# A change to a kernel

A Trainium2 kernel in raw Bass. Each change is traced through the code before it is run; then its result is given, and at the end why.

## The inputs

From the reference program:

~~~python
D_MODEL = 1024
BATCH = 1
SEQ = 512
DEPTH = 1
LRU_WIDTH = D_MODEL // 2
LRU_BLOCKS = 8
LRU_BLOCK = LRU_WIDTH // LRU_BLOCKS
CONV_WIDTH = 4
LRU_C = 8.0
NSA_HEADS = 8
HEAD_DIM = 64
NSA_WIDTH = NSA_HEADS * HEAD_DIM
NSA_KV_HEADS = 2
NSA_GROUP = NSA_HEADS // NSA_KV_HEADS
KV_WIDTH = NSA_KV_HEADS * HEAD_DIM
N_BRANCH = 3
CMP_STRIDE = 16
CMP_BLOCK = 2 * CMP_STRIDE
CMP_HIDDEN = 256
SEL_BLOCK = 64
SEL_TOPK = 16
WINDOW = 512
Q_BLOCK = 128
SEL_Q_CHUNK = 16
MIX_WIDTH = LRU_WIDTH + NSA_WIDTH
IN_SPLITS = (LRU_WIDTH, LRU_WIDTH, NSA_WIDTH, KV_WIDTH, KV_WIDTH, KV_WIDTH, KV_WIDTH, KV_WIDTH, KV_WIDTH, N_BRANCH * NSA_HEADS, NSA_WIDTH)
IN_WIDTH = sum(IN_SPLITS)
ATTN_SCALE = HEAD_DIM ** -0.5
NEG_INF = -1e30
FORCE = 1e6
EPS = 1e-6
kernel_name = 'hymba_rglru_nsa_alibi_adaln_block'
~~~

The reference program's inputs, by name, type and shape:

~~~text
x: float32 [1, 512, 1024]
c: float32 [1, 1024]
w_ada: float32 [1, 1024, 3072]
b_ada: float32 [1, 3072]
norm_g: float32 [1, 1024]
w_in: float32 [1, 1024, 2840]
conv_w: float32 [1, 4, 512]
conv_b: float32 [1, 512]
w_rg_a: float32 [1, 8, 64, 64]
b_rg_a: float32 [1, 512]
w_rg_x: float32 [1, 8, 64, 64]
b_rg_x: float32 [1, 512]
lru_lambda: float32 [1, 512]
cmp_pos_k: float32 [1, 32, 64]
cmp_w1_k: float32 [1, 2048, 256]
cmp_w2_k: float32 [1, 256, 64]
cmp_pos_v: float32 [1, 32, 64]
cmp_w1_v: float32 [1, 2048, 256]
cmp_w2_v: float32 [1, 256, 64]
g_q: float32 [1, 64]
g_k_cmp: float32 [1, 64]
g_k_slc: float32 [1, 64]
g_k_win: float32 [1, 64]
g_out_lru: float32 [1, 512]
g_out_nsa: float32 [1, 512]
w_out: float32 [1, 1024, 1024]
~~~

## The kernel

This version passes the check below. Parts that the changes do not touch are left out, as marked.

~~~python
import concourse.bass as bass
from concourse import mybir
ALU = mybir.AluOpType
ACT = mybir.ActivationFunctionType
AX = mybir.AxisListType
F32 = mybir.dt.float32
F32R = mybir.dt.float32r
I32 = mybir.dt.int32
P = 128
S = 512
D = 1024
T = S // P
KC = D // P
LRU = 512
CT = LRU // P
H = 8
KV = 2
G = H // KV
HD = 64
TAPS = 4
LRU_C = 8.0
CW = 32
NCMP = 31
MASKED = -1e30
EPS = 1e-6
SCALE = HD ** -0.5
# ... lines 27 to 31 left out
NG = 24
R_CW, R_CB, R_BA, R_BX, R_LAM, R_GL, R_GN, ROWS = 0, 4, 5, 6, 7, 8, 9, 10
Q_GQ, Q_GS, Q_GW, Q_GC, Q_POSK, Q_POSV, QROWS = 0, 1, 2, 3, 4, 20, 36
PIECES = ([("in", C_XLRU, 512, k) for k in (0, 4)] + [("in", C_KCMP, 256, 0)]
          + [("in", c, 512, k) for c in (C_KSLC, C_Q, C_ZNSA, C_ZLRU) for k in (0, 4)]
          + [("out", 512 * half, 512, ct) for ct in (0, 4) for half in (0, 1)])
# ... lines 38 to 44 stand in the diff
def build(nc, x, c, w_ada, b_ada, norm_g, w_in, conv_w, conv_b, w_rg_a, b_rg_a, w_rg_x, b_rg_x, lru_lambda,
          cmp_pos_k, cmp_w1_k, cmp_w2_k, cmp_pos_v, cmp_w1_v, cmp_w2_v, g_q, g_k_cmp, g_k_slc, g_k_win,
          g_out_lru, g_out_nsa, w_out, out):
    x, out = x[0], out[0]
# ... lines 49 to 64 left out
    w_hi = [sb(f"w_hi{n}", [P, 2048], r_hl + 16384 * n, F32R) for n in range(HL)]
    w_lo = [sb(f"w_lo{n}", [P, 2048], r_hl + 16384 * n + 8192, F32R) for n in range(HL)]
# ... lines 67 to 77 left out
    lru_c = sb("lru_c", [P, CT, S], r_x2)
# ... lines 79 to 84 left out
    k_st = sb("k_st", [P, 2, KV, 2, S], r_kt, F32R)
# ... lines 86 to 91 left out
    w24 = sb("w24", [P, KC, NG], r_qs + 4096)
    w24_hi = sb("w24_hi", [P, KC, NG], r_qs + 4864, F32R)
    w24_lo = sb("w24_lo", [P, KC, NG], r_qs + 5632, F32R)
    sc_sb = [sb(f"sc_sb{n}", [P, S], at) for n, at in enumerate((r_sb, r_sb + 2048, r_bc + 2048))]
    gacc = sb("gacc", [P, D], r_gb)
# ... lines 97 to 127 left out
    ident, ones = small("ident", [P, P]), small("ones", [P, P])
# ... lines 129 to 133 left out
    c_col, c_t, c_silu = start_small("c_col", [P, KC]), start_small("c_t", [P, KC]), small("c_silu", [P, KC])
# ... lines 135 to 137 left out
    hb, sp, n4sp, p4sp, gl_half = small("hb", [P, 2, CT]), small("sp", [P, CT]), small("n4sp", [P, CT]), small("p4sp", [P, CT]), small("gl_half", [P, CT])
# ... lines 139 to 147 left out
    ps = nc.alloc_psum_tensor("ps", [P, 8, 512], F32)
    names = {}
    def sem(name):
        names[name] = nc.alloc_semaphore(name)
        return names[name]
    rows_in, c_in, small_in, w24_in, bd_in, w2_in, bg_in, w1_in, xres_in, stored = [sem(n) for n in (
        "rows_in", "c_in", "small_in", "w24_in", "bd_in", "w2_in", "bg_in", "w1_in", "xres_in", "stored")]
# ... lines 155 to 170 stand in the diff
        "kc_ready", "vc_ready", "kv_sq", "k_sum", "q_sum", "kn_ready", "v_hi", "v_ready", "kt_mm", "k_hi", "k_lo", "k_ready", "q_sq",
        "qn_ready", "gate_mm", "gate_bc")]
    (bias_d, bias_h, bias_s, bias_ready, qt_mm, q_hi, q_st_ready, cs_mm, cs_sub, cs_biased, cp_ready, ct_mm, cpt_ready, cpv_mm, o_init,
     scores_done, biased, probs, pt_done, pt_hi_done, pt_lo_done, pv_done, o_scaled, o_added,
     zn_tanh, zn_ready, n_sq, y_ready, yt_mm, yn_hi_done, yn_ready, out_mm, out_gated, out_added, part_mm, part_ready, res_added,
     pchain, dchain, achain) = [sem(n) for n in (
# ... lines 177 to 179 left out
        "yn_ready", "out_mm", "out_gated", "out_added", "part_mm", "part_ready", "res_added", "pchain", "dchain", "achain")]
    def bank(b):
        return ps[:, b, :]
    def z_wait(eng, g):
        if g % T == T - 1:
            eng.wait_ge(piece_done, PZN + 2 * (g // T + 1))
        else:
            eng.wait_ge(z_done, (T - 1) * (g // T) + g % T + 1)
# ... lines 188 to 191 left out
    def item_wait(eng, it):
        n = ITEM_OF[it]
        eng.wait_ge(raw_in[n % RAW], 16 * (n // RAW + 1))
    def raw_of(it):
        return raw[ITEM_OF[it] % RAW]
# ... lines 197 to 200 left out
    def row_loads(sp):
        sp.dma_start(rows_a[R_CW:R_CW + TAPS, :], conv_w[0]).then_inc(rows_in, 16)
        for r, v in ((R_CB, conv_b), (R_BA, b_rg_a), (R_BX, b_rg_x), (R_LAM, lru_lambda), (R_GL, g_out_lru), (R_GN, g_out_nsa)):
            sp.dma_start(rows_a[r:r + 1, :], v).then_inc(rows_in, 16)
        for r, v in ((Q_GQ, g_q), (Q_GS, g_k_slc), (Q_GW, g_k_win), (Q_GC, g_k_cmp)):
            sp.dma_start(rows_b[r:r + 1, :].rearrange("o (e d) -> o e d", e=2),
                         v.unsqueeze(1).broadcast_to([1, 2, HD])).then_inc(rows_in, 16)
        for r, v in ((Q_POSK, cmp_pos_k), (Q_POSV, cmp_pos_v)):
            sp.dma_start(rows_b[r:r + 16, :], v[0].rearrange("(j e) d -> j (e d)", e=2)).then_inc(rows_in, 16)
    def small_loads(sp):
        sp.dma_start(w24[:], w_in.rearrange("(p k) n -> p k n", k=KC)[:, :, C_GATE:C_GATE + NG]).then_inc(w24_in, 16)
        for rep in range(2):
            sp.dma_start(w2k[:, :, rep * HD:rep * HD + HD], w2_dram[0].rearrange("(k p) n -> p k n", p=P)).then_inc(w2_in, 16)
        sp.dma_start(w2v[:], w2_dram[1].rearrange("(k p) n -> p k n", p=P)).then_inc(w2_in, 16)
        sp.wait_ge(pool_setup, 2)
        for m, w in enumerate((w_rg_a, w_rg_x)):
            for e in range(2):
                sp.dma_start(bd[e * HD:e * HD + HD, m, :, e * HD:e * HD + HD],
                              w[0].rearrange("(t e) i j -> e i t j", e=2)[e]).then_inc(bd_in, 16)
    def sync_program(sp):
# ... lines 221 to 226 stand in the diff
                src, dst = w_ada.rearrange("(p k) n -> p k n", k=KC)[:, p, 0:2048], slot[:]
            elif kind == "gate":
                src = w_ada.rearrange("(p k) n -> p k n", k=KC)[:, 2 * p:2 * p + 2, 2048:3072]
                dst = slot[:].rearrange("p (k n) -> p k n", k=2)
            else:
                side, c0, n_cols, k0 = PIECES[p]
                if side == "in":
                    src = w_in.rearrange("(p k) n -> p k n", k=KC)[:, k0:k0 + 2048 // n_cols, c0:c0 + n_cols]
                else:
                    src = w_out.rearrange("(k p) n -> p k n", p=P)[:, k0:k0 + 4, c0:c0 + n_cols]
                dst = wv(slot, p)
            sp.dma_start(dst, src).then_inc(raw_in[n % RAW], 16)
            if n == 0:
                for t in range(T):
# ... lines 241 to 248 stand in the diff
                sp.dma_start(w1[:], w1_dram[0].rearrange("(k p) n -> p k n", p=P)).then_inc(w1_in, 16)
            if (kind, p) == ("gate", 2):
                sp.wait_ge(hid_mm, 1)
                sp.dma_start(w1[:], w1_dram[1].rearrange("(k p) n -> p k n", p=P)).then_inc(w1_in, 16)
        sp.wait_ge(biased, UNITS)
        sp.dma_start(x_res[:], x.rearrange("(t p) n -> p t n", p=P)).then_inc(xres_in, 16)
        for n in range(2 * T):
            half, t = n // T, n % T
            sp.wait_ge(out_added, n + 1)
            sp.dma_start(out[t * P:(t + 1) * P, half * 512:half * 512 + 512], part[:, n, :]).then_inc(stored, 16)
        sp.wait_ge(stored, 16 * 2 * T)
    def pool_program(g):
        gp = nc.gpsimd
        gp.memset(ident[:], 0.0).then_inc(pchain, 1)
        g.wait_ge(pchain, 1)
        gp.affine_select(out=ident[:], in_=ident[:], compare_op=ALU.not_equal, fill=1.0, base=0,
                         pattern=[[-1, P]], channel_multiplier=1).then_inc(pool_setup, 1)
        gp.memset(bd[:], 0.0).then_inc(pool_setup, 1)
        gp.memset(valid[:], 1.0).then_inc(pchain, 1)
        g.wait_ge(pchain, 2)
        gp.affine_select(out=valid[:], in_=valid[:], compare_op=ALU.is_ge, fill=0.0, base=-31,
                         pattern=[[0, 1]], channel_multiplier=1).then_inc(pool_setup, 1)
        def lo(p):
            g.wait_ge(hi_done, p + 1)
            item_wait(g, ("w", p))
            gp.tensor_tensor(w_lo[p % HL][:], raw_of(("w", p))[:], w_hi[p % HL][:].bitcast(F32),
# ... lines 275 to 295 stand in the diff
        gp.iota(bias_c[:, 0, :], pattern=[[16, CW]], base=31, channel_multiplier=-1,
                allow_small_or_imprecise_dtypes=True).then_inc(bias_d, 1)
        gp.memset(mask_c[:], 0.0).then_inc(bias_d, 1)
        g.wait_ge(bias_s, 2)
        g.wait_ge(bias_d, 3)
        gp.affine_select(out=bias[:, :, S - P:S], in_=bias[:, :, S - P:S], compare_op=ALU.is_ge, fill=MASKED, base=0,
                         pattern=[[0, H], [-1, P]], channel_multiplier=1).then_inc(bias_ready, 1)
        gp.affine_select(out=mask_c[:], in_=mask_c[:], compare_op=ALU.is_ge, fill=MASKED, base=-31,
                         pattern=[[P, T], [-16, CW]], channel_multiplier=1).then_inc(bias_ready, 1)
        def o_add(grp):
            i, b, kv = grp // 4, grp % 4 // 2, grp % 2
            g.wait_ge(o_scaled, grp + 1)
            o = qn[:, i, kv * 256:kv * 256 + 256].rearrange("p (g d) -> p g d", g=G)
            if grp % 4 == 0:
                g.wait_ge(o_init, i + 1)
            n = pool_n[0]
            gp.tensor_tensor(o, o, xo[grp % 2][:, :, 0:HD], ALU.add).then_inc(pchain, 1)
            pool_n[0] += 1
# ... lines 314 to 325 stand in the diff
            g.wait_ge(part_ready, n + 1)
            gp.tensor_tensor(part[:, n, :], part[:, n, :], x_res[:, t, half * 512:half * 512 + 512], ALU.add).then_inc(res_added, 1)
    def act_program(act):
        sc = nc.scalar
        act.dma_start(c_col[:], c[0].rearrange("(p k) -> p k", k=KC)).then_inc(c_in, 16)
        act.dma_start(b_mod[:], b_ada[0, 0:2048].rearrange("(s p k) -> p s k", s=2, k=KC)).then_inc(small_in, 16)
        act.dma_start(ng_col[:], norm_g[0].rearrange("(p k) -> p k", k=KC)).then_inc(small_in, 16)
        def hi(p):
            item_wait(act, ("w", p))
            if p - HL >= PO:
                act.wait_ge(part_mm, T * (p - HL - PO + 1))
            elif p >= HL:
                act.wait_ge(piece_done, p - HL + 1)
            sc.activation(w_hi[p % HL][:], raw_of(("w", p))[:], ACT.Copy).then_inc(hi_done, 1)
        act.wait_ge(c_in, 16)
        sc.activation(c_t[:], c_col[:], ACT.Tanh, scale=0.5).then_inc(c_tanh, 1)
        for t in range(T):
            act.wait_ge(x_in[t], 16)
            if t >= 1:
                act.wait_ge(ssx_ready, t)
            sc.activation(junk[:], xn[:, t, :], ACT.Square, accum_out=ss_x[:, t:t + 1]).then_inc(ssx_ready, 1)
# ... lines 347 to 366 stand in the diff
            sc.activation(lru_x[:, ct, 3:S + 3], bank(ct), ACT.Copy).then_inc(lru_x_ready, 1)
        hi(3)
        act.wait_ge(g24_done, 1)
        sc.activation(g24_t[:], ps[0:NG, 7, :], ACT.Tanh, scale=0.5).then_inc(g24_tanh, 1)
        hi(4)
        def gelu_act(w):
            hid = bank((6, 0)[w])[:, 0:4 * CW].rearrange("p (m n) -> p m n", m=2)
            act.wait_ge(hid_mm, w + 1)
            sc.activation(gl_q[:, :, 0:2 * NCMP], hid[:, :, 0:2 * NCMP], ACT.Square).then_inc(gl_sq, 1)
# ... lines 376 to 386 stand in the diff
            row = bank(t).rearrange("p (b s n) -> p b s n", b=2, s=2)
            if t >= 2:
                act.wait_ge(k_sum, t - 1)
            sc.activation(sq[t % 2][:, 0:256].rearrange("p (b n) -> p b n", b=2), row[:, :, 0, :], ACT.Square).then_inc(kv_sq, 1)
            for b in range(2):
                sc.activation(v_hl[:, b, :, t, 0:HD], row[:, b, 1, :].rearrange("p (k d) -> p k d", k=KV), ACT.Copy).then_inc(v_hi, 1)
        hi(6)
        for ct in range(CT):
            for m in range(2):
                act.wait_ge(rg_mm, 2 * ct + m + 1)
                dst = (lru_c, lru_d)[m]
                sc.activation(dst[:, ct, :], bank(m), ACT.Tanh, scale=0.5, bias=hb[:, m, ct:ct + 1]).then_inc(rg_tanh, 1)
        for b in range(2):
            act.wait_ge(kt_mm, b + 1)
            for kv in range(KV):
                a = kv * HD
                sc.activation(k_st[a:a + HD, b, kv, 0, :], ps[a:a + HD, 2 + b, :], ACT.Identity,
                              scale=gk[a:a + HD, b:b + 1]).then_inc(k_hi, 1)
        hi(7)
        gelu_act(1)
        act.wait_ge(ix_ready, 1)
        act.wait_ge(rg_tanh, 2 * CT)
        for ct in range(CT):
            sc.activation(lru_d[:, ct, :], lru_c[:, ct, :], ACT.Exp, scale=n4sp[:, ct:ct + 1], bias=n4sp[:, ct:ct + 1]).then_inc(a_ready, 1)
# ... lines 411 to 452 left out
        def z_lru(ct):
            z_wait(act, T + ct)
            act.wait_ge(one_less_a2, 1)
            if ct >= 2:
                act.wait_ge(yl_full, ct - 1)
            sc.activation(lru_x[:, 1 + ct % 2, 0:S], bank(ct % 2), ACT.Tanh, scale=0.5).then_inc(zl_tanh, 1)
        def yl_hi_part(ct):
            act.wait_ge(yl_full, ct + 1)
            act.wait_ge(lru_ss, 1)
            sc.activation(yl_hi[:, ct, :], lru_h[:, ct, :], ACT.Copy).then_inc(yl_hi_ready, 1)
        def z_nsa(t):
            z_wait(act, t)
            act.wait_ge(lru_h_ready, CT)
            sc.activation(z_silu[:, t, :], bank(t % 2), ACT.Tanh, scale=0.5).then_inc(zn_tanh, 1)
        def o_squares(t):
# ... lines 468 to 470 left out
            sc.activation(pt_sq[:], qn[:, t, :], ACT.Square, accum_out=ss_n[:, t:t + 1]).then_inc(n_sq, 1)
        def yn_hi_part(t):
            act.wait_ge(yt_mm, t + 1)
            for ct in range(CT):
                sc.activation(yn_hi[:, ct, t * P:(t + 1) * P], bank(6)[:, ct * P:(ct + 1) * P], ACT.Identity,
# ... lines 476 to 494 stand in the diff
            if u in ZN_AT:
# ... lines 496 to 508 stand in the diff
        v = nc.vector
        n_link = [0]
        def link(ins):
            n_link[0] += 1
            ins.then_inc(dchain, 1)
            dve.wait_ge(dchain, n_link[0])
        def rsqrt(dst, src, tmp):
            link(v.tensor_scalar(tmp.bitcast(I32), src.bitcast(I32), 1, None, ALU.logical_shift_right))
            link(v.tensor_scalar(dst.bitcast(I32), tmp.bitcast(I32), -1.0, MAGIC, ALU.mult, ALU.add))
            for _ in range(3):
                link(v.tensor_tensor(tmp, dst, dst, ALU.mult))
                link(v.scalar_tensor_tensor(out=tmp, in0=tmp, scalar=-0.5, in1=src, op0=ALU.mult, op1=ALU.mult))
                link(v.scalar_tensor_tensor(out=dst, in0=tmp, scalar=1.5, in1=dst, op0=ALU.add, op1=ALU.mult))
        link(v.memset(ones[:], 1.0))
# ... lines 523 to 525 left out
        link(v.scalar_tensor_tensor(out=c_silu[:], in0=c_t[:], scalar=1.0, in1=c_col[:], op0=ALU.add, op1=ALU.mult))
        v.tensor_scalar(c_silu[:], c_silu[:], 0.5, None, ALU.mult).then_inc(c_ready, 1)
        def ada_acc(k):
            item_wait(dve, ("ada", k))
            r = raw_of(("ada", k))
            if k == 0:
                dve.wait_ge(c_ready, 1)
                v.tensor_scalar(macc[:], r[:], c_silu[:, k:k + 1], None, ALU.mult).then_inc(ada_used, 1)
            else:
                dve.wait_ge(ada_used, k)
                v.scalar_tensor_tensor(out=macc[:], in0=r[:], scalar=c_silu[:, k:k + 1], in1=macc[:], op0=ALU.mult,
                                       op1=ALU.add).then_inc(ada_used, 1)
        ada_acc(0)
        dve.wait_ge(ssx_ready, T)
        link(v.tensor_scalar(ss_x[:], ss_x[:], 1.0 / D, EPS, ALU.mult, ALU.add))
# ... lines 541 to 545 left out
        v.tensor_copy(cols_a[:].rearrange("p c r -> p (c r)"), bank(5)[:, 0:CT * ROWS]).then_inc(dchain, 1)
        n_link[0] += 1
        link(v.tensor_copy(cols_b[:], bank(5)[:, CT * ROWS:CT * ROWS + QROWS]))
        lam = cols_a[:, :, R_LAM]
# ... lines 550 to 555 stand in the diff
        v.scalar_tensor_tensor(out=s1[:], in0=mod[:, 1, :], scalar=1.0, in1=ng_col[:], op0=ALU.add, op1=ALU.mult).then_inc(s1_ready, 1)
        dve.wait_ge(s1_ready, 1)
        dve.wait_ge(xt_ready, 2 * T)
        def h_lo_part(k):
            dve.wait_ge(h_hi_ready, k + 1)
            v.tensor_tensor(h_lo[:, k, :], h_f[:, k, :], h_hi[:, k, :].bitcast(F32), ALU.subtract).then_inc(h_ready, 1)
        for k in range(KC):
            v.tensor_scalar(h_f[:, k, :], xT[:, k, :], s1[:, k:k + 1], mod[:, 0, k:k + 1], ALU.mult, ALU.add).then_inc(h_full, 1)
            dve.wait_ge(h_full, k + 1)
            h_lo_part(k)
        dve.wait_ge(h_ready, KC)
        dve.wait_ge(lam_exp, 1)
        link(v.tensor_scalar(lam_s[:], lam_e[:], 2.0, None, ALU.add))
# ... lines 569 to 571 left out
        link(v.tensor_scalar(sp[:], lam_2[:], 1.0 / 15, None, ALU.mult))
        for odd in (13, 11, 9, 7, 5, 3):
            link(v.scalar_tensor_tensor(out=sp[:], in0=sp[:], scalar=1.0 / odd, in1=lam_2[:], op0=ALU.add, op1=ALU.mult))
        link(v.scalar_tensor_tensor(out=sp[:], in0=sp[:], scalar=1.0, in1=lam_s[:], op0=ALU.add, op1=ALU.mult))
        link(v.tensor_scalar(lam_2[:], lam, -1.0, 0.0, ALU.mult, ALU.max))
        link(v.scalar_tensor_tensor(out=sp[:], in0=sp[:], scalar=2.0, in1=lam_2[:], op0=ALU.mult, op1=ALU.add))
        link(v.tensor_scalar(p4sp[:], sp[:], LRU_C / 2, None, ALU.mult))
        link(v.tensor_scalar(n4sp[:], sp[:], -LRU_C / 2, None, ALU.mult))
        for m, r in enumerate((R_BA, R_BX)):
# ... lines 581 to 583 left out
        for b, r in enumerate((Q_GS, Q_GW, Q_GC)):
            ins = v.scalar_tensor_tensor(out=gk[:, b:b + 1], in0=cols_b[:, Q_GQ:Q_GQ + 1], scalar=SCALE,
                                         in1=cols_b[:, r:r + 1], op0=ALU.mult, op1=ALU.mult)
            if b == 2:
                ins.then_inc(cols_ready, 1)
            else:
# ... lines 590 to 598 stand in the diff
                ins = v.scalar_tensor_tensor(out=lru_h[:, ct, :], in0=lru_x[:, ct, i:i + S],
                                             scalar=cols_a[:, ct, R_CW + i:R_CW + i + 1], in1=lru_h[:, ct, :],
                                             op0=ALU.mult, op1=ALU.add)
                if i == TAPS - 1:
                    ins.then_inc(xc_ready, 1)
                else:
                    link(ins)
        def cmp_stack(w):
            dve.wait_ge(piece_done, PC + 1)
            for kv in range(KV):
                for par in range(2):
                    for var in range(2):
                        src = ps[kv * HD:kv * HD + HD, 4 + w, :].rearrange("p (c j e) -> p e j c", j=8, e=2)[:, par]
                        q0 = (Q_POSK, Q_POSV)[w] + 8 * var
                        pos = cols_b[par * HD:par * HD + HD, q0:q0 + 8].unsqueeze(2).broadcast_to([HD, 8, CW])
                        ins = v.tensor_tensor(cmp_x[w][par * HD:par * HD + HD, var, :, kv, :], src, pos, ALU.add)
                        ins.then_inc(cx_ready, 1)
        cmp_stack(0)
        cmp_stack(1)
# ... lines 618 to 638 stand in the diff
            q = gl_q[:, :, 0:2 * NCMP]
            dve.wait_ge(gl_sq, w + 1)
            link(v.tensor_scalar(q, q, GELU_B, 1.0, ALU.mult, ALU.add))
            v.tensor_tensor(q, hid, q, ALU.mult).then_inc(gl_poly, 1)
            dve.wait_ge(gl_tanh, w + 1)
            if w == 0:
                o, i0, i1 = gl_g[:, :, 0:2 * NCMP], q, hid
                v.scalar_tensor_tensor(out=o, in0=i0, scalar=1.0, in1=i1, op0=ALU.add, op1=ALU.mult).then_inc(gl_ready, 1)
            else:
                link(v.memset(gl_g[:], 0.0))
                for m in range(2):
                    o = gl_g[:, m, :].rearrange("p (k n) -> p k n", k=KV)[:, :, 0:NCMP]
                    i0 = gl_q[:, m, 0:2 * NCMP].rearrange("p (k n) -> p k n", k=KV)
                    i1 = hid[:, m, :].rearrange("p (k n) -> p k n", k=KV)
                    ins = v.scalar_tensor_tensor(out=o, in0=i0, scalar=1.0, in1=i1, op0=ALU.add, op1=ALU.mult)
                    if m == 0:
                        link(ins)
                    else:
                        ins.then_inc(gl_ready, 1)
# ... lines 658 to 706 left out
        for ct in range(CT):
# ... lines 708 to 771 left out
        def out_factor(grp):
            i, b, kv = grp // 4, grp % 4 // 2, grp % 2
# ... lines 774 to 790 left out
        def z_lru(ct):
            dve.wait_ge(zl_tanh, ct + 1)
            dve.wait_ge(lru_sq, 1)
            tz = lru_x[:, 1 + ct % 2, 0:S]
            link(v.scalar_tensor_tensor(out=tz, in0=tz, scalar=1.0, in1=bank(ct % 2), op0=ALU.add, op1=ALU.mult))
            v.scalar_tensor_tensor(out=lru_h[:, ct, :], in0=tz, scalar=gl_half[:, ct:ct + 1], in1=lru_h[:, ct, :],
                                   op0=ALU.mult, op1=ALU.mult).then_inc(yl_full, 1)
        def yl_lo_dve(ct):
            dve.wait_ge(yl_hi_ready, ct + 1)
            v.tensor_tensor(yl_lo[:, ct, :], lru_h[:, ct, :], yl_hi[:, ct, :].bitcast(F32), ALU.subtract).then_inc(yl_ready, 1)
        def z_nsa(t):
            dve.wait_ge(zn_tanh, t + 1)
            v.scalar_tensor_tensor(out=z_silu[:, t, :], in0=z_silu[:, t, :], scalar=1.0, in1=bank(t % 2), op0=ALU.add,
                                   op1=ALU.mult).then_inc(zn_ready, 1)
# ... lines 805 to 814 left out
        def yn_lo_part(t):
            dve.wait_ge(yn_hi_done, CT * (t + 1))
            for ct in range(CT):
                v.scalar_tensor_tensor(out=yn_lo[:, ct, t * P:(t + 1) * P], in0=bank(6)[:, ct * P:(ct + 1) * P],
                                       scalar=gn_half[:, ct:ct + 1], in1=yn_hi[:, ct, t * P:(t + 1) * P].bitcast(F32),
                                       op0=ALU.mult, op1=ALU.subtract).then_inc(yn_ready, 1)
        for u in range(UNITS + 4):
# ... lines 822 to 830 left out
            if u == 5:
                dve.wait_ge(lru_ss, 1)
                v.tensor_scalar(ss_l[:], bank(6)[:, 0:T], 1.0 / LRU, EPS, ALU.mult, ALU.add).then_inc(ssl_ready, 1)
            if u == RSL_AT:
# ... lines 835 to 860 stand in the diff
        link(v.tensor_scalar(ss_n[:], ss_n[:], 1.0 / S, EPS, ALU.mult, ALU.add))
        rsqrt(rs_n[:], ss_n[:], nt1[:, 0:T])
        for n in range(2 * T):
            half, t = n // T, n % T
# ... lines 865 to 871 left out
            v.tensor_tensor(part[:, n, :], part[:, n, :], tail[n % 2][:], ALU.add).then_inc(out_added, 1)
    def pe_program(pe):
        mm = nc.tensor.matmul
        tr = nc.tensor.transpose
        pe.wait_ge(rows_in, 16 * 13)
        pe.wait_ge(pool_setup, 1)
        for ct in range(CT):
# ... lines 879 to 885 stand in the diff
                pe.wait_ge(xt_ready, n - 3)
            for q in range(4):
                k = 4 * j + q
                last = tr(bank(n % 4)[:, q * P:(q + 1) * P], xn[:, t, k:D:KC], ident[:])
            last.then_inc(xt_psum, 1)
        pe.wait_ge(ada_used, KC)
        for j in range(2 * KC):
            s, kk = j // KC, j % KC
# ... lines 894 to 899 stand in the diff
            a_hi, a_lo = acts
            j = cols
            dst = bank(b)
# ... lines 903 to 907 left out
            for n, (l, r) in enumerate(pairs):
                ins = mm(dst, l, r, start=(first and n == 0), stop=(last and n == 2))
            return ins
        def group_step(p0, j, banks, weights_still, n_tiles=4, n_k=4):
            k, b = j // n_tiles, j % n_tiles
            p, kk = p0 + k // n_k, k % n_k
            if j % (n_tiles * n_k) == 0:
                piece_in(p)
            ins = triple(p, kk, banks[b], k, (h_hi[:, k, :], h_lo[:, k, :]), b, k == 0, k == KC - 1, weights_still)
            if j % (n_tiles * n_k) == n_tiles * n_k - 1:
                ins.then_inc(piece_done, 1)
        for j in range(32):
            if j % 4 == 0:
                pe.wait_ge(h_ready, j // 4 + 1)
            group_step(PX, j, (0, 1, 2, 3), True)
        pe.wait_ge(w24_ready, 1)
        for k in range(KC):
            for n, (a, w) in enumerate(((h_lo, w24_hi), (h_hi, w24_lo), (h_hi, w24_hi))):
                last = mm(ps[0:NG, 7, :], w[:, k, :], a[:, k, :], start=(k == 0 and n == 0), stop=(k == KC - 1 and n == 2))
# ... lines 927 to 930 left out
        for t in range(T):
            last = tr(bank(7)[:, t * NG:(t + 1) * NG], g24_t[:, t * P:(t + 1) * P], ident[0:NG, 0:NG])
# ... lines 933 to 938 left out
        def cmp_hidden(w, b):
            pe.wait_ge(w1_in, 16 * (w + 1))
            pe.wait_ge(cx_ready, 8 * (w + 1))
            for m in range(2):
                for j in range(16):
                    var, j8 = j // 8, j % 8
                    last = mm(bank(b)[:, m * 2 * CW:m * 2 * CW + 2 * NCMP], w1[:, j, m * P:(m + 1) * P],
# ... lines 946 to 952 left out
        for m in range(2):
            last = mm(bank(6)[:, 0:2 * NCMP], w2k[:, m, :], gl_g[:, m, 0:2 * NCMP], start=(m == 0), stop=(m == 1))
# ... lines 955 to 968 left out
        for ct in range(CT):
            for m in range(2):
                if ct >= 1:
                    pe.wait_ge(rg_tanh, 2 * ct + m - 1)
                mm(bank(m), bd[:, m, ct, :], lru_h[:, ct, :], start=True, stop=True).then_inc(rg_mm, 1)
            if ct == 0:
                for b in range(2):
                    for t in range(T):
                        pe.wait_ge(kn_ready, 2 * (t + 1))
                        last = tr(bank(2 + b)[:, t * P:(t + 1) * P], kn[:, t, b * P:(b + 1) * P], ident[:])
                    last.then_inc(kt_mm, 1)
        pe.wait_ge(rg_tanh, 2 * CT)
        cmp_hidden(1, 0)
        for j in range(16, 32):
            group_step(PQ, j, (4, 5, 6, 7), False)
        def value_weights():
            pe.wait_ge(gl_ready, 2)
            pe.wait_ge(k_lo, 2 * KV)
            for g in range(G):
                for kv in range(KV):
                    for m in range(2):
                        last = mm(ps[g * CW:(g + 1) * CW, 3, kv * HD:(kv + 1) * HD], gl_g[:, m, kv * CW:(kv + 1) * CW],
# ... lines 991 to 1001 stand in the diff
            if i >= 1:
                pe.wait_ge(o_init, i)
            if i == 1:
                pe.wait_ge(ssl_ready, 1)
            for a in range(H // 2):
                last = tr(bank(6)[:, a * P:(a + 1) * P], qn[:, i, a * P:(a + 1) * P], ident[:])
            last.then_inc(qt_mm, 1)
        def cmp_scores(i):
            pe.wait_ge(q_st_ready, 2 * (i + 1))
            pe.wait_ge(kc_ready, 1)
            for h in range(H):
                for part in range(2):
                    last = mm(bank(6)[:, h * CW:(h + 1) * CW], q_st[i % 2][:, h, :], kc_st[:, part, h // G, :],
                              start=(part == 0), stop=(part == 1))
            last.then_inc(cs_mm, 1)
        def cmp_turn(i):
            pe.wait_ge(cp_ready, i + 1)
            for kv in range(KV):
                last = tr(bank(6)[:, kv * P:(kv + 1) * P], c_s[:, kv * G:(kv + 1) * G, :].rearrange("p g n -> p (g n)"), ident[:])
            last.then_inc(ct_mm, 1)
        def cmp_values(i):
            pe.wait_ge(cpt_ready, i + 1)
            pe.wait_ge(vc_ready, 2 * G)
            for kv in range(KV):
                last = mm(bank(6)[:, kv * 256:(kv + 1) * 256], c_pt[:, kv, :], v_blk[:, kv, :], start=True, stop=True)
            last.then_inc(cpv_mm, 1)
        def scores(u):
# ... lines 1029 to 1035 stand in the diff
                pe.wait_ge(biased, u - 1)
            pe.wait_ge(q_st_ready, 2 * (i + 1))
            for part in range(2):
                last = mm(score_bank(u)[:, 0:n], q_st[i % 2][:, h, :], k_st[:, b, h // G, part, 0:n], start=(part == 0), stop=(part == 1))
            last.then_inc(scores_done, 1)
        def turn(u):
# ... lines 1042 to 1046 left out
            for kt in range(u // (2 * H) + 1):
                last = tr(turned_bank(u)[:, kt * P:(kt + 1) * P], sc_sb[u % 3][:, kt * P:(kt + 1) * P], ident[:])
            last.then_inc(pt_done, 1)
        def values(u):
# ... lines 1051 to 1054 left out
            for kt in range(i + 1):
                for n, part in enumerate((pt_lo, pt_hi)):
                    last = mm(bank(7)[:, h % G * P:(h % G + 1) * P], part[u % 2][:, kt * P:(kt + 1) * P],
                              v_hl[:, b, h // G, kt, :], start=(kt == 0 and n == 0), stop=(kt == i and n == 1))
            last.then_inc(pv_done, 1)
        def filler(j):
# ... lines 1061 to 1064 left out
            if g < 2 * T:
# ... lines 1066 to 1077 left out
                ins = triple(p, k % 4, t % 2, k, (h_hi[:, k, :], h_lo[:, k, :]), t, k == 0, k == KC - 1, g >= T)
# ... lines 1079 to 1082 left out
            else:
# ... lines 1084 to 1092 left out
                ins = triple(PO + half, kk, n % 2, kk, (yl_hi[:, kk, :], yl_lo[:, kk, :]), t, kk == 0, kk == CT - 1, False)
                if kk == CT - 1:
                    ins.then_inc(part_mm, 1)
        def y_turn(t):
            pe.wait_ge(y_ready, t + 1)
            if t >= 1:
                pe.wait_ge(yn_ready, CT * t)
            else:
                pe.wait_ge(o_init, T)
            for ct in range(CT):
                last = tr(bank(6)[:, ct * P:(ct + 1) * P], z_silu[:, t, ct * P:(ct + 1) * P], ident[:])
            last.then_inc(yt_mm, 1)
        def attention_step(u):
            i, r = u // (2 * H), u % (2 * H)
            if u < UNITS:
                scores(u)
            if u >= 4:
                values(u - 4)
            for j in FILL_OF.get(u, ()):
# ... lines 1112 to 1123 stand in the diff
                if r == 12:
                    cmp_turn(i + 1)
                if r == 14:
                    cmp_values(i + 1)
        for j in range(4):
            filler(j)
        pe.wait_ge(gate_used, 4)
        pe.wait_ge(k_lo, KV)
        for half in range(2):
            mm(bank(2 - half), ones[:], gacc[:, half * 512:half * 512 + 512], start=True, stop=True).then_inc(gate_mm, 1)
# ... lines 1134 to 1146 left out
        for n in range(2 * T):
# ... lines 1148 to 1151 left out
            if n == 2:
                pe.wait_ge(biased, UNITS)
                pe.wait_ge(pt_lo_done, UNITS)
                y_turn(T - 1)
# ... lines 1156 to 1160 left out
            for kk in range(CT):
                ins = triple(p, kk, OUT_BANKS[n], kk, (yn_hi[:, kk, :], yn_lo[:, kk, :]), t, kk == 0, kk == CT - 1, False)
            ins.then_inc(out_mm, 1)
    FILL0 = 16
    FILL_OF = {}
    for g, start in zip(range(2, 2 * T), (3, 9, 18, 24, 30, 36)):
        for k in range(KC):
            FILL_OF.setdefault(start + k * 2 // 3, []).append(g * KC + k)
# ... lines 1169 to 1179 stand in the diff
    with nc.Block() as block:
        block.sync(sync_program)
        block.gpsimd(pool_program)
        block.scalar(act_program)
# ... lines 1184 to 1207 left out
~~~

## The check

Each version is built for the chip and then run in the instruction-level simulator with its race detector on. The run must end, and the outputs must be finite and agree with the reference within bounds. A version can fail by a data race, a semaphore race, a deadlock, NaN or inf, wrong values, a read of memory that it has not written, or a refusal by the build. The simulator fills memory that was never written with NaN and refuses most reads of bytes that still belong to an earlier tile. The race detector takes semaphore waits and drains, with what follows from them, as order. Queue order serves between TensorE's matmuls and transposes, except in the row-tile case below; on another engine it does not order a compute instruction's write after an earlier compute instruction's read, whatever the distance. It also counts as data races, when nothing orders them, two engines on one PSUM bank and 32-partition quadrant, reads included; two matmuls from different row tiles of one tiling mode into one bank and quadrant; and two Pool instructions in which different Q7 cores both read or both write the same 16 partitions, the cores being counted from each operand's start partition. A wait on an engine's compute instruction covers its earlier compute instructions. Most reads of SBUF or PSUM bytes last written under another tensor's name are refused, padding included.

## Change 1, to the kernel above

~~~diff
--- before.py
+++ after.py
@@ -38,7 +38,7 @@
 NP = len(PIECES)
 PX, PC, PKV, PQ, PZN, PZL, PO = 0, 2, 3, 5, 7, 9, 11
 RAW, HL = 3, 2
-ITEMS = ([("ada", k) for k in range(6)] + [("w", 0)] + [("ada", k) for k in range(6, KC)]
+ITEMS = ([("ada", k) for k in range(4)] + [("w", 0)] + [("ada", k) for k in range(4, KC)]
          + [("w", p) for p in range(1, 4)] + [("gate", 0), ("w", 4), ("gate", 1), ("w", 5), ("gate", 2), ("w", 6), ("gate", 3)]
          + [("w", p) for p in range(7, NP)])
 ITEM_OF = {it: n for n, it in enumerate(ITEMS)}
@@ -155,16 +155,16 @@
     x_in = [sem(f"x_in{t}") for t in range(T)]
     raw_in = [sem(f"raw_in{n}") for n in range(RAW)]
     (pool_setup, dve_setup, c_tanh, c_ready, cols_done, cols_ready, ssx_ready, rsx_ready, xn_ready, xt_psum, xt_ready,
-     ada_used, ada_mm, gacc_ready, s1_ready, h_full, h_hi_ready, h_ready, hi_done, lo_done, piece_done, z_done, gate_used) = [sem(n) for n in (
+     ada_used, ada_mm, gacc_ready, s1_ready, h_full, h_hi_ready, h_ready, hi_done, lo_first, lo_done, piece_done, z_done, gate_used) = [sem(n) for n in (
         "pool_setup", "dve_setup", "c_tanh", "c_ready", "cols_done", "cols_ready", "ssx_ready", "rsx_ready", "xn_ready", "xt_psum",
-        "xt_ready", "ada_used", "ada_mm", "gacc_ready", "s1_ready", "h_full", "h_hi_ready", "h_ready", "hi_done", "lo_done", "piece_done",
+        "xt_ready", "ada_used", "ada_mm", "gacc_ready", "s1_ready", "h_full", "h_hi_ready", "h_ready", "hi_done", "lo_first", "lo_done", "piece_done",
         "z_done", "gate_used")]
     (w24_hi_ready, w24_ready, g24_done, g24_tanh, g24_turned, gates_ready, lam_exp, lam_ready, lru_x_ready, xc_ready, rg_mm,
-     rg_tanh, ix_ready, a_ready, one_less_a2, sqrt_ready, lru_h_ready, lru_sq, lru_ss, ssl_ready, rsl_ready,
+     rg_tanh, ix_ready, a_ready, one_less_a2, sqrt_ready, lru_h_ready, lru_sq, lru_sum, lru_ss, ssl_ready, rsl_ready,
      zl_tanh, yl_full, yl_hi_ready, yl_ready) = [sem(n) for n in (
         "w24_hi_ready", "w24_ready", "g24_done", "g24_tanh", "g24_turned", "gates_ready", "lam_exp", "lam_ready", "lru_x_ready",
         "xc_ready", "rg_mm", "rg_tanh", "ix_ready", "a_ready", "one_less_a2", "sqrt_ready", "lru_h_ready", "lru_sq",
-        "lru_ss", "ssl_ready", "rsl_ready", "zl_tanh", "yl_full", "yl_hi_ready", "yl_ready")]
+        "lru_sum", "lru_ss", "ssl_ready", "rsl_ready", "zl_tanh", "yl_full", "yl_hi_ready", "yl_ready")]
     (cx_ready, hid_mm, gl_sq, gl_poly, gl_tanh, gl_ready, cw2_mm, kc_sq, kc_ss, kc_full, kc_hi, kc_ready, vc_ready,
      kv_sq, k_sum, q_sum, kn_ready, v_hi, v_ready, kt_mm, k_hi, k_lo, k_ready, q_sq, qn_ready, gate_mm, gate_bc) = [sem(n) for n in (
         "cx_ready", "hid_mm", "gl_sq", "gl_poly", "gl_tanh", "gl_ready", "cw2_mm", "kc_sq", "kc_ss", "kc_full", "kc_hi",
@@ -221,6 +221,8 @@
         for n, (kind, p) in enumerate(ITEMS):
             if n >= RAW:
                 k0, p0 = ITEMS[n - RAW]
+                if (k0, p0) == ("w", 0):
+                    sp.wait_ge(lo_first, 1)
                 sp.wait_ge({"ada": ada_used, "gate": gate_used, "w": lo_done}[k0], p0 + 1)
             slot = raw[n % RAW]
             if kind == "ada":
@@ -241,8 +243,14 @@
                     sp.dma_start(xn[:, t, :], x[t * P:(t + 1) * P, :]).then_inc(x_in[t], 16)
             if n == RAW - 1:
                 row_loads(sp)
-            if (kind, p) == ("ada", 5):
+            if (kind, p) == ("w", 1):
                 small_loads(sp)
+            if (kind, p) == ("w", 8):
+                for b in range(2):
+                    for kv in range(KV):
+                        a, o = kv * HD, (1 - kv) * HD
+                        sp.wait_ge(k_lo, 2 * b + kv + 1)
+                        sp.dma_start(k_st[o:o + HD, b, kv].bitcast(F32), k_st[a:a + HD, b, kv].bitcast(F32)).then_inc(k_ready, 16)
             if (kind, p) == ("w", 2):
                 sp.wait_ge(gacc_ready, 1)
                 sp.dma_start(gacc[0:1, :], b_ada[0:1, 2048:3072]).then_inc(bg_in, 16)
@@ -275,21 +283,15 @@
                              ALU.subtract).then_inc(lo_done, 1)
         g.wait_ge(lam_ready, 1)
         gp.memset(gacc[:], 0.0).then_inc(gacc_ready, 1)
+        g.wait_ge(hi_done, 1)
+        item_wait(g, ("w", 0))
+        gp.tensor_tensor(w_lo[0][:, 0:1024], raw_of(("w", 0))[:, 0:1024], w_hi[0][:, 0:1024].bitcast(F32),
+                         ALU.subtract).then_inc(lo_done, 1)
+        lo(1)
         g.wait_ge(w24_hi_ready, 1)
         gp.tensor_tensor(w24_lo[:], w24[:], w24_hi[:].bitcast(F32), ALU.subtract).then_inc(w24_ready, 1)
-        for p in range(PQ + 2):
+        for p in range(2, PQ + 3):
             lo(p)
-        g.wait_ge(lo_done, 7)
-        for b in range(2):
-            for kv in range(KV):
-                a, o = kv * HD, (1 - kv) * HD
-                for hl, done in enumerate((k_hi, k_lo)):
-                    g.wait_ge(done, 2 * b + kv + 1)
-                    if b + kv + hl > 0:
-                        g.wait_ge(k_ready, 4 * b + 2 * kv + hl)
-                    gp.tensor_copy(k_st[o:o + HD, b, kv, hl, :], k_st[a:a + HD, b, kv, hl, :]).then_inc(k_ready, 1)
-        g.wait_ge(k_ready, 8)
-        lo(7)
         g.wait_ge(hid_mm, 2)
         gp.iota(bias[:, 0, :], pattern=[[1, S]], base=-(S - P), channel_multiplier=-1,
                 allow_small_or_imprecise_dtypes=True).then_inc(bias_d, 1)
@@ -314,12 +316,15 @@
             g.wait_ge(pchain, pool_n[0])
             gp.tensor_tensor(o, o, xo[grp % 2][:, :, HD:P], ALU.add).then_inc(o_added, 1)
             g.wait_ge(o_added, grp + 1)
+        g.wait_ge(lru_sq, 1)
+        gp.tensor_tensor(lru_c[:, 0:2, :], lru_c[:, 0:2, :], lru_c[:, 2:4, :], ALU.add).then_inc(lru_sum, 1)
+        g.wait_ge(lru_sum, 1)
+        gp.tensor_tensor(lru_c[:, 0, :], lru_c[:, 0, :], lru_c[:, 1, :], ALU.add).then_inc(lru_sum, 1)
         pool_n = [2]
         for grp in range(4 * T):
             if grp in LO_AT:
                 lo(LO_AT[grp])
             o_add(grp)
-        lo(14)
         g.wait_ge(xres_in, 16)
         for n in range(2 * T):
             half, t = n // T, n % T
@@ -347,20 +352,21 @@
         act.wait_ge(rsx_ready, 1)
         for t in range(T):
             sc.activation(xn[:, t, :], xn[:, t, :], ACT.Copy, scale=rs_x[:, t:t + 1]).then_inc(xn_ready, 1)
-        act.wait_ge(w24_in, 16)
-        sc.activation(w24_hi[:], w24[:], ACT.Copy).then_inc(w24_hi_ready, 1)
         act.wait_ge(lam_ready, 1)
         sc.activation(lam_e[:], lam_abs[:], ACT.Exp, scale=-1.0).then_inc(lam_exp, 1)
+        hi(0)
         for n in range(2 * T):
             t, j = n // 2, n % 2
             act.wait_ge(xt_psum, n + 1)
             sc.activation(xT[:, 4 * j:4 * j + 4, t * P:(t + 1) * P],
                           bank(n % 4).rearrange("p (k n) -> p k n", k=4), ACT.Copy).then_inc(xt_ready, 1)
-        hi(0)
-        hi(1)
+        act.wait_ge(xt_ready, 2 * T)
         act.wait_ge(s1_ready, 1)
         for k in range(KC):
             sc.activation(h_hi[:, k, :], xT[:, k, :], ACT.Identity, scale=s1[:, k:k + 1], bias=mod[:, 0, k:k + 1]).then_inc(h_hi_ready, 1)
+        hi(1)
+        act.wait_ge(w24_in, 16)
+        sc.activation(w24_hi[:], w24[:], ACT.Copy).then_inc(w24_hi_ready, 1)
         hi(2)
         act.wait_ge(piece_done, PX + 2)
         for ct in range(CT):
@@ -376,11 +382,11 @@
             act.wait_ge(gl_poly, w + 1)
             sc.activation(gl_q[:, :, 0:2 * NCMP], gl_q[:, :, 0:2 * NCMP], ACT.Tanh, scale=GELU_A).then_inc(gl_tanh, 1)
         gelu_act(0)
+        hi(5)
         act.wait_ge(cw2_mm, 1)
         sc.activation(gl_t[:, 0:2 * NCMP], bank(6)[:, 0:2 * NCMP], ACT.Square, scale=0.5).then_inc(kc_sq, 1)
         act.wait_ge(kc_full, 1)
         sc.activation(kc_st[:, 0, :, 0:NCMP], gl_t[:, 0:2 * NCMP].rearrange("p (k n) -> p k n", k=KV), ACT.Copy).then_inc(kc_hi, 1)
-        hi(5)
         act.wait_ge(piece_done, PKV + 2)
         act.wait_ge(g24_turned, 1)
         for t in range(T):
@@ -476,19 +482,19 @@
                               scale=gn_half[:, ct:ct + 1]).then_inc(yn_hi_done, 1)
         for u in range(UNITS + 2):
             i, r = u // (2 * H), u % (2 * H)
-            if u in HI_AT:
-                hi(HI_AT[u])
             if u >= 2:
                 pt_hi_part(u - 2)
             if u < UNITS:
                 prob(u)
+            if u in HI_AT:
+                hi(HI_AT[u])
             if u == 2:
                 act.wait_ge(lru_h_ready, CT)
                 sc.activation(lru_c[:], lru_h[:], ACT.Square).then_inc(lru_sq, 1)
             if i + 1 < T and u < UNITS:
                 if r == 7:
                     q_hi_part(i + 1)
-                if r == 10:
+                if r == 11:
                     cmp_exp(i + 1)
                 if r == 13:
                     cmp_pt(i + 1)
@@ -496,13 +502,12 @@
                 z_nsa(ZN_AT.index(u))
             if u in ZL_AT:
                 z_lru(ZL_AT.index(u))
-            if u - 1 in ZL_AT:
-                yl_hi_part(ZL_AT.index(u - 1))
+            if u - 2 in ZL_AT:
+                yl_hi_part(ZL_AT.index(u - 2))
             if u in SQ_AT:
                 o_squares(SQ_AT.index(u))
-            if u - 1 in Y_AT:
-                yn_hi_part(Y_AT.index(u - 1))
-        hi(14)
+            if u - 2 in Y_AT:
+                yn_hi_part(Y_AT.index(u - 2))
         yn_hi_part(T - 1)
         o_squares(T - 1)
     def dve_program(dve):
@@ -550,6 +555,11 @@
         v.scalar_tensor_tensor(out=lam_abs[:], in0=lam, scalar=-1.0, in1=lam, op0=ALU.mult, op1=ALU.max).then_inc(lam_ready, 1)
         for k in range(3, KC):
             ada_acc(k)
+            if k == 4:
+                dve.wait_ge(hi_done, 1)
+                item_wait(dve, ("w", 0))
+                v.tensor_tensor(w_lo[0][:, 1024:2048], raw_of(("w", 0))[:, 1024:2048], w_hi[0][:, 1024:2048].bitcast(F32),
+                                ALU.subtract).then_inc(lo_first, 1)
         dve.wait_ge(ada_mm, 1)
         dve.wait_ge(small_in, 32)
         link(v.tensor_tensor(mod[:], bank(4)[:, 0:2 * KC].rearrange("p (s k) -> p s k", s=2), b_mod[:], ALU.add))
@@ -590,9 +600,25 @@
                 link(ins)
         v.memset(lru_x[:, :, 0:3], 0.0).then_inc(dchain, 1)
         n_link[0] += 1
+        def gate_acc(n):
+            item_wait(dve, ("gate", n))
+            r = raw_of(("gate", n))[:].rearrange("p (k n) -> p k n", k=2)
+            for j in range(2):
+                k = 2 * n + j
+                if k == 0:
+                    dve.wait_ge(bg_in, 16)
+                ins = v.scalar_tensor_tensor(out=gacc[:], in0=r[:, j, :], scalar=c_silu[:, k:k + 1], in1=gacc[:],
+                                             op0=ALU.mult, op1=ALU.add)
+                if j == 0:
+                    link(ins)
+                else:
+                    ins.then_inc(gate_used, 1)
+            dve.wait_ge(gate_used, n + 1)
+        gate_acc(0)
         for ct in range(CT):
             dve.wait_ge(lru_x_ready, ct + 1)
-            dve.wait_ge(dchain, n_link[0])
+            if ct == 0:
+                dve.wait_ge(dchain, n_link[0])
             link(v.tensor_scalar(lru_h[:, ct, :], lru_x[:, ct, 0:S], cols_a[:, ct, R_CW:R_CW + 1],
                                  cols_a[:, ct, R_CB:R_CB + 1], ALU.mult, ALU.add))
             for i in range(1, TAPS):
@@ -618,21 +644,6 @@
         dve.wait_ge(g24_turned, 1)
         v.tensor_scalar(gates[:], bank(7)[:, 0:T * NG].rearrange("p (t n) -> p t n", t=T), 0.5, 0.5, ALU.mult,
                         ALU.add).then_inc(gates_ready, 1)
-        def gate_acc(n):
-            item_wait(dve, ("gate", n))
-            r = raw_of(("gate", n))[:].rearrange("p (k n) -> p k n", k=2)
-            for j in range(2):
-                k = 2 * n + j
-                if k == 0:
-                    dve.wait_ge(bg_in, 16)
-                ins = v.scalar_tensor_tensor(out=gacc[:], in0=r[:, j, :], scalar=c_silu[:, k:k + 1], in1=gacc[:],
-                                             op0=ALU.mult, op1=ALU.add)
-                if j == 0:
-                    link(ins)
-                else:
-                    ins.then_inc(gate_used, 1)
-            dve.wait_ge(gate_used, n + 1)
-        gate_acc(0)
         gate_acc(1)
         def gelu_dve(w):
             hid = bank((6, 0)[w])[:, 0:4 * CW].rearrange("p (m n) -> p m n", m=2)[:, :, 0:2 * NCMP]
@@ -835,26 +846,26 @@
                 dve.wait_ge(ssl_ready, 1)
                 rsqrt(rs_l[:], ss_l[:], nt1[:, 0:T])
             if i + 1 < T and u < UNITS:
-                if r == 7:
+                if r == 8:
                     q_lo_part(i + 1)
-                if r == 9:
+                if r == 10:
                     cmp_soft(i + 1)
-                if r == 11:
+                if r == 12:
                     cmp_factor(i + 1)
                 if r == 15:
                     cmp_out(i + 1)
-            if u in ZN_AT:
-                z_nsa(ZN_AT.index(u))
-            if u in ZL_AT:
-                z_lru(ZL_AT.index(u))
+            if u - 1 in ZN_AT:
+                z_nsa(ZN_AT.index(u - 1))
             if u - 1 in ZL_AT:
-                yl_lo_dve(ZL_AT.index(u - 1))
+                z_lru(ZL_AT.index(u - 1))
+            if u - 3 in ZL_AT:
+                yl_lo_dve(ZL_AT.index(u - 3))
             if u in PART_AT:
                 part_out(PART_AT.index(u))
             if u in Y_AT:
                 y_rows(Y_AT.index(u))
-            if u - 1 in Y_AT:
-                yn_lo_part(Y_AT.index(u - 1))
+            if u - 3 in Y_AT:
+                yn_lo_part(Y_AT.index(u - 3))
         y_rows(T - 1)
         yn_lo_part(T - 1)
         dve.wait_ge(n_sq, T)
@@ -879,7 +890,7 @@
             tr(bank(5)[:, ct * ROWS:(ct + 1) * ROWS], rows_a[:, ct * P:(ct + 1) * P], ident[0:ROWS, 0:ROWS])
         tr(bank(5)[:, CT * ROWS:CT * ROWS + QROWS], rows_b[:], ident[0:QROWS, 0:QROWS]).then_inc(cols_done, 1)
         for n in range(2 * T):
-            pe.wait_ge(ada_used, 4 if n < 5 else 7)
+            pe.wait_ge(ada_used, 6)
             t, j = n // 2, n % 2
             pe.wait_ge(xn_ready, t + 1)
             if n >= 4:
@@ -894,6 +905,8 @@
             last = mm(bank(4)[:, j:j + 1], macc[:, s * D + kk:(s + 1) * D:KC], ones[:, 0:1], start=True, stop=True)
         last.then_inc(ada_mm, 1)
         def piece_in(p):
+            if p == 0:
+                pe.wait_ge(lo_first, 1)
             pe.wait_ge(lo_done, p + 1)
         def triple(p, kk, b, k, acts, cols, first, last, weights_still, rows=None):
             wh, wl = wv(w_hi[p % HL], p)[:, kk, :], wv(w_lo[p % HL], p)[:, kk, :]
@@ -991,11 +1004,10 @@
                                   w2v[:, m, :], start=(m == 0), stop=(m == 1))
             last.then_inc(cw2_mm, 1)
         def lru_squares():
-            pe.wait_ge(lru_sq, 1)
+            pe.wait_ge(lru_sum, 2)
             pe.wait_ge(o_init, 1)
             for t in range(T):
-                for ct in range(CT):
-                    last = mm(bank(6)[:, t:t + 1], lru_c[:, ct, t * P:(t + 1) * P], ones[:, 0:1], start=(ct == 0), stop=(ct == CT - 1))
+                last = mm(bank(6)[:, t:t + 1], lru_c[:, 0, t * P:(t + 1) * P], ones[:, 0:1], start=True, stop=True)
             last.then_inc(lru_ss, 1)
         def q_turn(i):
             pe.wait_ge(qn_ready, 3)
@@ -1029,7 +1041,8 @@
             i, b, h = u // (2 * H), u % (2 * H) // H, u % H
             n = (i + 1) * P
             if u == 0:
-                pe.wait_ge(k_ready, 8)
+                pe.wait_ge(k_lo, 2 * KV)
+                pe.wait_ge(k_ready, 16 * 2 * KV)
                 pe.wait_ge(gate_bc, 2)
                 pe.wait_ge(qn_ready, T)
             if u >= 2:
@@ -1112,12 +1125,12 @@
                 filler(j)
             if 2 <= u < UNITS + 2:
                 turn(u - 2)
-            if u == 3:
+            if u == 4:
                 lru_squares()
-            if u in Y_AT:
-                y_turn(Y_AT.index(u))
+            if u - 1 in Y_AT:
+                y_turn(Y_AT.index(u - 1))
             if i + 1 < T and u < UNITS:
-                if r == 7:
+                if r == 6:
                     q_turn(i + 1)
                 if r == 9:
                     cmp_scores(i + 1)
@@ -1169,11 +1182,11 @@
     for n in range(2 * T):
         for kk in range(CT):
             FILL_OF.setdefault(46 + 2 * n + kk // 2, []).append(2 * T * KC + n * CT + kk)
-    ZN_AT, ZL_AT, PART_AT = [1, 2, 9, 15], [24, 30, 36, 42], [48 + 2 * n for n in range(2 * T)]
-    HI_AT = {12: 9, 15: 10, 39: 11, 42: 12, 54: 13}
-    LO_AT = {2: 9, 3: 10, 9: 11, 10: 12, 13: 13}
+    ZN_AT, ZL_AT, PART_AT = [0, 1, 8, 14], [23, 29, 35, 41], [48 + 2 * n for n in range(2 * T)]
+    HI_AT = {12: 9, 15: 10, 39: 11, 42: 12, 54: 13, 62: 14}
+    LO_AT = {2: 9, 3: 10, 9: 11, 10: 12, 13: 13, 15: 14}
     RSL_AT = 44
-    SQ_AT, Y_AT = [28, 44, 59], [51, 54, 60]
+    SQ_AT, Y_AT = [28, 44, 60], [49, 53, 60]
     OUT_BANKS = [0, 1, 2, 3, 4, 5, 6, 7]
     tail = [sb(f"tail{n}", [P, S], r_sb + 2048 * n) for n in range(2)]
     pt_sq = sb("pt_sq", [P, S], r_x1)
~~~

### Trace

1. The diff, hunk by hunk.
- `ITEMS`: `("w",0)` moves from n=6 to n=4; raw slots, `raw_in`.
- Semaphores: `lo_first` and `lru_sum` are new.
- SP: waits `lo_first` before slot reuse; `small_loads` moves behind `("w",1)`; four SBUF-to-SBUF DMAs mirror `k_st` after `("w",8)`, `k_ready` += 16.
- Pool: `lo(0)` becomes columns 0:1024; `lo(1)` precedes `w24_lo`; the `k_st` copies go, with their waits; two adds on `lru_c`; `lo(14)` enters `LO_AT`.
- ACT: `hi(0)` earlier; `xt_ready` wait; `hi(1)` and `w24_hi` later; `hi(5)` earlier; loop offsets; `hi(14)` enters `HI_AT`.
- DVE: columns 1024:2048 of `w_lo[0]`; `gate_acc(0)` earlier; `dchain` wait only at ct 0; loop offsets.
- PE: `ada_used` 6; `lo_first` in `piece_in(0)`; `lru_squares` reads `lru_c[:,0]`; `scores(0)` waits; offsets.
- Tables `ZN_AT`, `ZL_AT`, `HI_AT`, `LO_AT`, `SQ_AT`, `Y_AT`.

2. Raw ring, RAW=3. n=0..3 ada0-3, n=4 w0 (slot 1), 5 ada4, 6 ada5, 7 ada6 (slot 1), 8 ada7, 9 w1, 10 w2, 11 w3, 12 gate0, 13 w4, 14 gate1, 15 w5, 16 gate2, 17 w6, 18 gate3, 19 w7, 20 w8, 21 w9. Slot 1 has three readers of w0. n=7 waits `lo_first` 1 (DVE half) and `lo_done` 1 (Pool half); both follow `hi_done` 1, which covers ACT. PE's `piece_in(0)` waits both halves. Covered.

3. Startup cycle? `hi(0)` follows `lam_e`, needing `lam_ready`, which DVE gives before `ada_acc(3)`. w0 loads at `ada_used` 2. DVE runs ada3, ada4, its half (needs `hi_done` 1), ada5, so `ada_used` reaches 6. ada6 needs `lo_done` 1: Pool needs only `lam_ready`, `hi_done` 1. PE's x transposes wait `ada_used` 6, and the ACT copies that depend on them come after `hi(0)`. No loop.

4. `small_loads` after n=9 (wait `ada_used` 6). `w24_hi` comes after `h_hi` and `hi(1)`; Pool does `lo(1)`, then waits `w24_hi_ready`. PE needs `lo_done` 2 at j=16, which needs `hi(1)`, behind `h_hi`, behind `s1_ready`, which depends on no piece. `w24` sits at `r_qs + 4096`, and its DMA carries no wait of its own; moving it later only adds waits in front. Earlier tenants of `r_qs` are in left-out lines.

5. `gate_acc(0)` before the conv. gate0 (n=12) needs `lo_done` 2; `bg_in` follows n=10 (`ada_used` 7, `gacc_ready`) . n=11 needs `ada_used` 8. All are met without the conv. The `dchain` wait at ct 0 still covers the `lru_x` memset; `link` inside `gate_acc` counts past it, and later ct trips are behind further `link` waits.

6. `hi(5)` before the `cw2_mm` wait. It needs w5 (n=15, `gate_used` 1) and `piece_done` 4, piece PKV. PE's lines between `cmp_hidden(0)` and the `w2k` matmul are left out. If `cw2_mm` 1 did not gate piece 3, nothing blocks; if PE waited `kc_sq` before finishing piece 3 there would be a cycle, which the printed lines do not show.

7. The `k_st` mirror. Index `2*b+kv+1` matches ACT's `k_hi` order. The DMA reads both hl parts of partitions a:a+64 after `k_lo` 1..4. The lo part is a difference against the hi part, so DVE's wait on `k_hi` is implied, though its lines are left out. Destinations are the other half of the same (b, kv), disjoint from ACT/DVE writes and from each other. Both sides are bitcast to F32, and the Trainium skill, "DMA: Bandwidth & Descriptors", makes a float32r destination a cast reserved for GpSimd; the bitcast avoids that. Four DMAs share `k_ready`, and the sole printed wait is the full 64. n=20 waits `lo_done` 7; `lo(7)` now runs without `k_lo`; w9 is first used at u=12, after `scores(0)`. The old copies wrote after `g.wait_ge(lo_done, 7)`; SP's n=20 wait is the same value, and `k_lo` follows ACT's own writes into `r_kt`. One open point: FP32R matmuls now read bytes whose writer is an F32-typed DMA. Whether the build objects, the Trainium skill does not say.

8. removed The `iota` into `bias` now follows only `lo(7)` and `hid_mm` 2. PE's `cmp_hidden(1,0)` comes after the `kn` transposes and `rg_tanh` 8, so `kn` and the gate matmul operands are finished. `lo(7)` follows `hi(7)`, which ACT issues after the `k_hi` writes, so its completion covers them. DVE's `k_lo` writes read PSUM, `gk` and `k_st` only. The address of `bias` is left out; the printed lines give no overlap.

9. `lru_c` adds. Pool waits `lru_sq` 1 (ACT u=2), adds halves, waits `lru_sum` 1, adds again; same partitions, so each Q7 core stays on its own 16. The sum over ct then the ones matmul over partitions equals the old accumulation. `prob(0..2)` need `bias_ready`, given earlier on Pool. `o_add(0)` comes later, unblocked by u=2. The second add is followed by `o_add` or `lo` on other bytes. Reuse of `r_x2`: `yl_hi_part` waits `lru_ss` 1, which now follows `lru_sum` 2 and both adds.

10. Bank 6, tile i=0. PE: `lru_squares` u=4, `q_turn(1)` u=6 waiting `ssl_ready` (DVE u=5, needs `lru_ss`). ACT `q_hi` r=7, DVE `q_lo` r=8, PE scores r=9, DVE soft r=10, ACT exp r=11, DVE factor r=12, PE turn r=12, ACT r=13, PE r=14, DVE r=15. PE's `cmp_turn` at r=12 needs ACT step 11, which needs `scores(11)`, issued in the PE step before. No cycle.

11. `y_turn` at PE u=50, 54, 61 (i=3, bank 6 free of cmp work, `o_init` T waited). DVE `y_rows` 49, 53, 60; ACT `yn_hi` 51, 55, 62; DVE `yn_lo` 52, 56, 63. `y_turn(1)` at 54 waits `yn_ready` 4 from DVE 52; `y_turn(2)` at 61 waits 8 from 56. `y_rows(2)` at DVE 60 needs group 11 added; `values(47)` is at PE 51. `o_squares(0)` at 28 precedes; `o_squares(2)` at ACT 60 and `y_rows(2)` both read `qn`, and their waits are left out.

12. z groups, banks t%2. Fills for g=2 run u=3..7, needing DVE `z_nsa(0)` at u=1. ACT `z_nsa(2)` at u=8 follows `prob(8)`; PE has g=2 done by step 7. g=3: 9..13, ACT 14. g=4: 18..22, ACT 23, DVE 24; g=5 24..28 uses bank 1; g=6 at 30 needs bank 0, freed at 24. g=7: 36..40, ACT 41, DVE 42, `yl_hi` 43, `yl_lo` 44, out fills from 46. Each consumer trails its producer.

13. `hi(14)` at ACT 62 waits `part_mm` 8; the last fill n=7 is at u=60, 61. `lo(14)` at grp 15, before `o_add(15)`, needs only `hi_done` 15. w14 (n=26) needs `lo_done` 12. `hi(13)` at 54 needs `part_mm` 4, n=3 ends at u=53. Counts hold.

14. Weighing. No printed line gives a certain fault. The riskiest new access is the DMA mirror of `k_st`, closed by `sp.wait_ge(k_lo, 2*b+kv+1)` and `pe.wait_ge(k_ready, 16*2*KV)`. Remaining risks are a build refusal of the F32-written FP32R operand, then a race on aliased buffers after the Pool waits left. The forecast is a pass.

Verdict before the run: it passes the check (chance of passing: 57 in 100).

### Result

The version passed the check.

## Why change 1 passed

A near version failed with a data race:

~~~text
RaceCondition: Single-core race (core 0)
READ(xT_66) without proper synchronization with prior op WRITE(xT_66) which is Activation instruction #19, but this READ is only synchronized with Activation instructions through #18.
Prior Instruction I-483 : ACT Activation wait:S[xt_psum]>=5 out=[dt.float32@xT_66_set+256:[[4096, 128], [512, 4], [1, 128]]] in=[dt.float32@ps_set:[[4096, 128], [1, 512]], 0, 1, 0] func=ActivationFunctionType.Copy  update:S[xt_ready]++1
[cut]
~~~

From that version to this one:

~~~diff
--- before.py
+++ after.py
@@ -361,4 +361,5 @@
             sc.activation(xT[:, 4 * j:4 * j + 4, t * P:(t + 1) * P],
                           bank(n % 4).rearrange("p (k n) -> p k n", k=4), ACT.Copy).then_inc(xt_ready, 1)
+        act.wait_ge(xt_ready, 2 * T)
         act.wait_ge(s1_ready, 1)
         for k in range(KC):
~~~

The fragile place is ScalarE reading back its own `xT`. `act.wait_ge(xt_ready, 2 * T)` orders all 8 copies before the `h_hi` activations. The check's rule decides the case: semaphore waits and what follows from them count as order, and the message shows that ACT queue order did not.

The near version lacks that wait. The writer I-483 waits `xt_psum>=5` at offset 256, so it is copy n=4 (t=2). The reader is likely the first `h_hi` activation, since DVE already waits `xt_ready` 8. Its `s1_ready` wait leads back through `ada_mm` to `pe.wait_ge(xt_ready, n - 3)`, at most 4, which covers copies 0 to 3. That matches "through #18" against #19.

Before the change, `hi(0)` and `hi(1)` stood between the copies and `h_hi`. `hi(1)` waited for the `("w", 1)` load (n=9), which waited `lo_done` 1, hence `hi_done` 1, a later ACT instruction covering every copy. The change moved `hi(0)` ahead of the copies and `hi(1)` behind `h_hi`, cutting that chain.

The Trainium skill, "VectorE: DVE Perf Modes", says that AWS's compiler likewise treats a same-engine read-after-write as needing a semaphore. Behaviour on the chip: not run.

The trace in hindsight. No step decided it: step 1 lists the `xt_ready` wait, no step tests it, and step 14 ranks the `k_st` mirror riskiest.

Step 4, `s1_ready` "depends on no piece": it needs `ada_used` 8, and ada6 (n=7) waits `lo_first` 1 and `lo_done` 1, piece 0. Steps 3 and 13, "needs only", hold in effect: both Pool subtractions also run `item_wait`, but `hi` runs the same wait first, so `hi_done` already implies that load.

Steps 4, 6, 7, 8, 9, 10 and 11 rested partly on left-out lines (`r_qs` tenants, PE order, `k_lo` waits, `bias` address, tenants of `r_x2`, `cp_ready`, `qn` readers).

The result settles, for build and simulator, the F32-written `k_st` operand, the step 6 cycle and aliasing after the removed Pool waits.

To carry over. When instructions move within one engine's program, list the orders that their waits supplied indirectly to neighbours. For each read of a buffer that the same engine wrote, follow the remaining waits and check that their count reaches the last write.
